# A change to a kernel

A Trainium2 kernel in raw Bass. Each change is traced through the code before it is run; then its result is given, and at the end why.

## The inputs

From the reference program:

~~~python
D_MODEL = 1024
BATCH = 1
SEQ = 1024
DEPTH = 1
CONV_WIDTH = D_MODEL // 2
RWKV_WIDTH = D_MODEL - CONV_WIDTH
RWKV_HEAD = 64
RWKV_HEADS = RWKV_WIDTH // RWKV_HEAD
CONV_K = 31
DECAY_LORA = 64
A_LORA = 64
GATE_LORA = 160
D_FF = 2816
FFN_CONV_K = 3
N_RWKV_IN = 3 * RWKV_WIDTH + DECAY_LORA + A_LORA + GATE_LORA
N_IN = 2 * CONV_WIDTH + N_RWKV_IN
RWKV_SPLITS = (RWKV_WIDTH, 2 * RWKV_WIDTH, 3 * RWKV_WIDTH,
               3 * RWKV_WIDTH + DECAY_LORA, 3 * RWKV_WIDTH + DECAY_LORA + A_LORA)
RMS_EPS = 1e-6
LN_EPS = 1e-5
LNX_EPS = 64e-5
DEPTH_2 = 2
HEAD_DIM = 64
ATTN_WIDTH = D_MODEL
N_Q_HEADS = ATTN_WIDTH // HEAD_DIM
N_KV_HEADS = N_Q_HEADS // 4
Q_PER_KV = N_Q_HEADS // N_KV_HEADS
KV_WIDTH = N_KV_HEADS * HEAD_DIM
WINDOW = 128
ATTN_BLOCK = 128
D_INNER = D_MODEL
SSM_HEAD_DIM = 64
N_SSM_HEADS = D_INNER // SSM_HEAD_DIM
N_SSM_GROUPS = 2
SSM_HEADS_PER_GROUP = N_SSM_HEADS // N_SSM_GROUPS
D_STATE = 128
CONV_WIDTH_2 = 4
CHUNK = 128
RMS_EPS_2 = 1e-5
def setup_inputs(seed=0):
    out = dict(first_inputs(seed))
    for name, value in second_inputs(seed + 1).items():
        if name != "x":
            out[name + "_2"] = value
    return out
def setup_inputs(seed=0):
    import zlib
    import numpy as np
    out = dict(_drawn_inputs(seed))
    spreads = {}
    factors = {'mix_post_g': 3.131,
     'conv_dw_b': 6.601,
     'conv_ln_g': 3.947,
     'conv_ln_b': 8.0,
     'w2': 4.409,
     'k_k': 4.347,
     'k_a': 3.777,
     'lnx_g': 5.781,
     'lnx_b': 8.0,
     'ffn_pre_g': 2.762,
     'ffn_post_g': 3.897,
     'ffn_dw_b': 6.919,
     'conv_b_2': 5.768,
     'd_skip_2': 2.752,
     'ssm_norm_w_2': 8.0,
     'sinks_2': 5.386}
    for name, (base, spread) in spreads.items():
        noise = np.random.default_rng([zlib.crc32(name.encode()), seed]).standard_normal(out[name].shape)
        drawn = base * np.exp(spread * noise) if base else spread * noise
        out[name] = __import__('jax').numpy.asarray(drawn.astype(out[name].dtype))
    for name, factor in factors.items():
        out[name] = (out[name] * factor).astype(out[name].dtype)
    return out
~~~

## The kernel

This version passes the check below. Parts that the changes do not touch are left out, as marked.

~~~python
from collections import namedtuple
from contextlib import ExitStack
import numpy as np
import concourse.bass as bass
from concourse import mybir
F32 = mybir.dt.float32
F32R = mybir.dt.float32r
ACT = mybir.ActivationFunctionType
ALU = mybir.AluOpType
AX = mybir.AxisListType.X
P = 128
T = 1024
D = 1024
TT = T // P
KT = D // P
# ... lines 16 to 20 left out
HD = 64
# ... lines 22 to 33 left out
DI = 1024
SH = DI // HD
SG = 2
# ... lines 37 to 68 left out
    block = (r // BLK) == (n // BLK)
# ... lines 70 to 85 left out
def alloc(m, ctx, name, shape, dtype=F32):
    m.tensors += 1
    return ctx.enter_context(m.nc.sbuf_tensor(f"{name}_sb{m.tensors}", shape, dtype))
# ... lines 89 to 92 left out
    def __init__(self, nc, t):
        self.nc, self.t = nc, t
        self.ctx = ExitStack()
        self.tensors = 0
        self.phases = 0
        self.used = []
# ... lines 99 to 101 left out
    m.PS = m.ctx.enter_context(nc.psum_tensor("PS", [P, 8, 512], F32))
    m.cols = sb("cols", [P, NCOLS])
# ... lines 104 to 106 left out
    m.small = sb("small", [P, 64])
    m.silu_c = sb("silu_c", [P, KT])
    m.HT = None
    m.col = lambda name, k=0, n=1: m.cols[:, COLS[name][0] + k:COLS[name][0] + k + n]
    m.const = lambda name: m.consts[:, CONSTS[name][0]:CONSTS[name][0] + CONSTS[name][1]]
    return m
class Chain:
    def __init__(self, eng, sem):
        self.eng, self.sem, self.n = eng, sem, 0
    def __call__(self, ins):
        self.n += 1
        ins.then_inc(self.sem, 1)
        self.eng.wait_ge(self.sem, self.n)
def phase(m, names):
    m.phases += 1
    handles = [m.nc.alloc_semaphore(f"{n}_{m.phases}") for n in names.split()]
    m.used += handles
    return namedtuple("Signals", names)(*handles)
# ... lines 125 to 130 left out
    def __init__(self, m, s, sub, slots, bank, row):
        self.m, self.s, self.sub, self.slots, self.bank, self.row = m, s, sub, slots, bank, row
        self.k_in = [s.k_in0, s.k_in1, s.k_in2, s.k_in3, s.k_in4, s.k_in5, s.k_in6, s.k_in7]
    def load(self, sp, k):
        at = 3 * D * self.sub
# ... lines 136 to 144 left out
    def move(self, act):
        act.wait_ge(self.s.rows, 1)
        self.m.nc.scalar.copy(self.row, self.m.PS[:, self.bank, :]).then_inc(self.s.rows_out, 1)
# ... lines 148 to 156 left out
        both = m.small[:, 32:32 + 2 * KT]
        turned = m.PS[:, self.bank, :].rearrange("p (c g a) -> p g c a", c=4, g=4)[:, :, :, 0]
# ... lines 159 to 166 left out
def bank2(m, b, rows=P):
    return m.PS[0:rows, 2 * b:2 * b + 2, :].rearrange("p a b -> p (a b)")
# ... lines 169 to 171 left out
    def __init__(self, m, src, norm, HH, HL, X, ev, ada_room=None):
        self.m, self.src, self.norm, self.HH, self.HL = m, src, norm, HH, HL
        self.X, self.ev = X, ev.rearrange("p (a b) -> p a b", a=2)
        self.s = s = phase(m, self.signals + (self.ada_signals if ada_room else ""))
        self.x_in = [s.in0, s.in1, s.in2, s.in3, s.in4, s.in5, s.in6, s.in7]
        self.ada = AdaRows(m, s, norm, ada_room[:-1], KT - 1, ada_room[-1]) if ada_room else None
        self.rstd, self.eps = m.small[:, TT:2 * TT], m.small[:, 2 * TT:2 * TT + 1]
        self.sums = m.small[:, 0:TT]
# ... lines 180 to 184 left out
    def sync(self, sp, first_weights=None):
# ... lines 186 to 276 left out
def half_product(m, pe, WH, WL, HH, HL, bank, half, ready=None):
# ... lines 278 to 285 left out
    nc, t, PS = m.nc, m.t, m.PS
# ... lines 287 to 294 left out
        block = ctx.enter_context(nc.Block())
# ... lines 296 to 303 left out
        rows = width
# ... lines 305 to 307 left out
        pair = lambda n: n % 4
# ... lines 309 to 421 left out
    nc, t, PS = m.nc, m.t, m.PS
    QW = 2 * P
    SLOTS = 3
    with ExitStack() as ctx:
        SQ = alloc(m, ctx, "squares", [P, 2, T])
# ... lines 427 to 438 left out
        block = ctx.enter_context(nc.Block())
        R = lambda q: RKQ[:, q]
        K = lambda q: RKQ[:, CT + q]
        Q = lambda q: RKQ[:, 2 * CT + q]
        eps = m.small[:, 0:1]
        both = m.small[:, 32:32 + 2 * KT]
        rows = lambda g: slice(32 * g, 32 * g + 32)
        part = lambda g: slice(QW * g, QW * (g + 1))
        pair = lambda n: PS[:, 2 * n:2 * n + 2, :].rearrange("p a b -> p (a b)")
        wide = lambda n: PS[:, 2 * n:2 * n + 2, :]
# ... lines 449 to 477 left out
            def spread(n, q, src, sem, count):
                pick = m.const("headpick")[:, q * P:(q + 1) * P]
                for a in range(2):
                    for b in range(2):
                        g = 2 * b + a
                        last = pe.matmul(PS[:, 2 * n + b, part(a)], pick[rows(g)], src[rows(g)], start=True, stop=True)
                    last.then_inc(sem, 1)
                    if a == 0:
                        pe.wait_ge(sem, count)
# ... lines 487 to 583 left out
            def square(q):
                if q >= 2:
                    act.wait_ge(s.ss, q - 1)
                nc.scalar.activation(SQ[:, q % 2], K(q), ACT.Square, scale=m.col("k_k", q)).then_inc(s.sq, 1)
# ... lines 588 to 591 left out
            def exps(q):
                act.wait_ge(s.scan, q + 1)
                act.wait_ge(s.kmod, min(q + 3, CT))
                if q >= 2:
                    act.wait_ge(s.ex_done, q - 1)
                nc.scalar.activation(EX[:, q % 2, 0], CS[:, q], ACT.Exp, scale=DECAY).then_inc(s.ex, 1)
                nc.scalar.activation(EX[:, q % 2, 1], CS[:, q], ACT.Exp, scale=-DECAY).then_inc(s.ex, 1)
# ... lines 599 to 642 left out
        def _(pool):
            pool.wait_ge(s.lnc, 1)
            for q in range(CT):
                nc.gpsimd.tensor_tensor(MIX[:, q], MIX[:, q], LB[:], ALU.subtract).then_inc(s.centred, 1)
# ... lines 647 to 721 left out
    nc, t, PS = m.nc, m.t, m.PS
# ... lines 723 to 731 left out
        S = alloc(m, ctx, "state", [P, 3, CT, HD])
        st = alloc(m, ctx, "stats", [P, 2, 4, RH])
# ... lines 734 to 742 left out
        block = ctx.enter_context(nc.Block())
        state = lambda k, c: S[:, (2 * k + c) % 3]
# ... lines 745 to 759 left out
        plan = []
# ... lines 761 to 778 left out
        plan = [step for _, step in sorted(plan, key=lambda step: round(step[0], 3))]
        count, filled, emptied, before, last_in, done = {"act": 0, "dve": 0}, {}, {}, {}, {}, 0
        for k, g, name, eng, banks in plan:
# ... lines 782 to 793 left out
        def empty(eng, key):
            who, n = emptied[key]
            eng.wait_ge(s.act if who == "act" else s.dve, n)
        every = [(f, par, 4 * par + f, 2 * f + par) for f in range(CT) for par in range(2)]
        half = lambda c: slice(c * CH, (c + 1) * CH)
# ... lines 799 to 801 left out
        def _(sp):
            sp.dma_start(LNX[:, 0], t.lnx_g.to_broadcast([P, CW])).then_inc(s.rows_in, 16)
            sp.dma_start(LNX[:, 1], t.lnx_b.to_broadcast([P, CW])).then_inc(s.rows_in, 16)
# ... lines 805 to 959 left out
            def square(k):
                empty(act, (k, k % 2, "Y"))
                nc.scalar.activation(Y2k(k), Yk(k), ACT.Square).then_inc(s.squared, 1)
            def root(k):
                act.wait_ge(s.varied, k + 1)
                nc.scalar.activation(st[:, k % 2, 1], st[:, k % 2, 1], ACT.Sqrt, scale=1.0 / HD, bias=m.small[:, 0:1]
                                     ).then_inc(s.rooted, 1)
# ... lines 967 to 1118 left out
    nc, t, PS = m.nc, m.t, m.PS
# ... lines 1120 to 1125 left out
        tmp = alloc(m, ctx, "scaled", [P, 2, D])
# ... lines 1127 to 1129 left out
        block = ctx.enter_context(nc.Block())
        ss, rstd, eps = m.small[:, 0:TT], m.small[:, TT:2 * TT], m.small[:, 2 * TT:2 * TT + 1]
        G = TT // 2
# ... lines 1133 to 1225 left out
    nc, t, PS = m.nc, m.t, m.PS
# ... lines 1227 to 1233 left out
        block = ctx.enter_context(nc.Block())
# ... lines 1235 to 1313 left out
def down_projection(m, MID, GM, src, dst, ahead):
    nc, t, PS = m.nc, m.t, m.PS
    SLOTS, LAST = 5, 4
    with ExitStack() as ctx:
# ... lines 1318 to 1323 left out
        X = MID[:, 0:TT]
# ... lines 1325 to 1327 left out
        block = ctx.enter_context(nc.Block())
        ss, base, rstd, eps = (m.small[:, 2 * i * TT:2 * (i + 1) * TT] for i in range(4))
        eps = eps[:, 0:1]
# ... lines 1331 to 1347 left out
        def _(pool):
            for i in range(len(steps)):
                pool.wait_ge(raw_in[i % 2], 16 * (i // 2 + 1))
                if i >= SLOTS:
                    pool.wait_ge(s.used, i - SLOTS + 1)
                nc.gpsimd.tensor_copy(WH[:, i % SLOTS], RAW[:, i % 2]).then_inc(s.whigh, 1)
                pool.wait_ge(s.whigh, i + 1)
                nc.gpsimd.tensor_tensor(WL[:, i % SLOTS], RAW[:, i % 2], WH[:, i % SLOTS], ALU.subtract
                                        ).then_inc(s.split, 1)
# ... lines 1357 to 1385 left out
        def _(act):
# ... lines 1387 to 1410 left out
            for k in range(TT):
# ... lines 1412 to 1416 left out
                nc.scalar.activation(rstd[:, k:k + 1], ss[:, TT + k:TT + k + 1], ACT.Sqrt, scale=1.0 / D,
                                     bias=base[:, k:k + 1]).then_inc(s.rooted, 1)
# ... lines 1419 to 1439 left out
class Ahead:
    def __init__(self, m, raw, layer, w, at):
        self.raw = raw
        self.src = w[:, at:at + P].rearrange("(k p) n -> p k n", p=P)
        self.ahead_in = m.nc.alloc_semaphore(f"ahead_in_{layer}")
    def load(self, sp):
        sp.dma_start(self.raw, self.src).then_inc(self.ahead_in, 16)
class TurnedIn:
    def __init__(self, m, HH, HL):
        self.m, self.HH, self.HL = m, HH, HL
        self.s = phase(m, "turned high low")
    def at(self, n):
        return slice(None), n % KT, slice(n // KT * NH, (n // KT + 1) * NH)
    def tensor(self, pe, half):
        m, s = self.m, self.s
        for n in range(half * KT, half * KT + KT):
# ... lines 1456 to 1461 left out
            last.then_inc(s.turned, 1)
    def ready(self, pe, half, k):
        pe.wait_ge(self.s.low, half * KT + k + 1)
    def scalar(self, act):
        for n in range(2 * KT):
            act.wait_ge(self.s.turned, n + 1)
            self.m.nc.scalar.copy(self.HH[self.at(n)], self.m.PS[:, n % 4, :]).then_inc(self.s.high, 1)
    def vector(self, dve):
        for n in range(2 * KT):
            dve.wait_ge(self.s.high, n + 1)
# ... lines 1472 to 1483 stand in the diff
        sp.dma_start(self.rows[:, 1], self.a_log.to_broadcast([P, SH])).then_inc(self.s.par_in, 16)
    def scalar_raw(self, act):
        s, nc = self.s, self.m.nc
        act.wait_ge(s.par_in, 32)
        nc.scalar.activation(self.rows[:, 1], self.rows[:, 1], ACT.Exp).then_inc(s.e, 1)
        act.wait_ge(s.ab, 1)
        nc.scalar.activation(self.tmp[:, 0], self.DT[:], ACT.Abs).then_inc(s.e, 1)
        act.wait_ge(s.e, 2)
        nc.scalar.activation(self.tmp[:, 1], self.tmp[:, 0], ACT.Exp, scale=-1.0).then_inc(s.e, 1)
    def scalar_sums(self, act):
        s, nc = self.s, self.m.nc
        act.wait_ge(s.sums, 1)
        nc.scalar.activation(self.EI[:], self.sums, ACT.Exp).then_inc(s.ex, 1)
        nc.scalar.mul(self.NA[:], self.sums, -1.0).then_inc(s.acs, 1)
    def scalar_ends(self, act):
        s, nc = self.s, self.m.nc
        act.wait_ge(s.last, 1)
# ... lines 1501 to 1506 stand in the diff
        ax, e, sv, z, poly = (self.tmp[:, i] for i in range(5))
        by_head = lambda ap: ap.rearrange("p (c h) -> p c h", h=SH)
        every = lambda row: row.unsqueeze(1).to_broadcast([P, TT, SH])
        dve.wait_ge(s.par_in, 32)
        v.tensor_tensor(by_head(self.DT[:]), by_head(self.DT[:]), every(self.rows[:, 0]), ALU.add).then_inc(s.ab, 1)
        dve.wait_ge(s.e, 3)
        do(v.tensor_scalar(sv, e, 2.0, None, ALU.add))
        do(v.reciprocal(sv, sv))
        do(v.tensor_tensor(sv, sv, e, ALU.mult))
        do(v.tensor_tensor(z, sv, sv, ALU.mult))
# ... lines 1517 to 1521 left out
        do(v.scalar_tensor_tensor(out=self.DT[:], in0=self.DT[:], scalar=0.0, in1=poly, op0=ALU.max, op1=ALU.add))
        do(v.scalar_tensor_tensor(out=by_head(self.DA[:]), in0=by_head(self.DT[:]), scalar=-1.0,
                                  in1=every(self.rows[:, 1]), op0=ALU.mult, op1=ALU.mult))
        dve.wait_ge(s.acs, 1)
        dve.wait_ge(s.last, 1)
        dve.wait_ge(s.ex, 2)
        v.tensor_tensor(self.DE[:], self.ends, self.NA[:], ALU.add).then_inc(s.ex, 1)
    def tensor_sums(self, pe):
        pe.wait_ge(self.s.chain, 5 + 2 * 7 + 3)
        pe.matmul(self.sums, self.m.const("tri"), self.DA[:], start=True, stop=True).then_inc(self.s.sums, 1)
# ... lines 1532 to 1537 stand in the diff
    with ExitStack() as ctx:
        KH = alloc(m, ctx, "k", [P, 4, T])
        V = alloc(m, ctx, "v", [P, TT, KVW])
# ... lines 1541 to 1543 left out
        ST = alloc(m, ctx, "staged", [P, 2, T])
# ... lines 1545 to 1556 left out
        block = ctx.enter_context(nc.Block())
# ... lines 1558 to 1573 left out
        before = {job: sum(o[0] in ("xbc", "zs") for o in staged[:j] if slot[o] == slot[job])
# ... lines 1575 to 1582 left out
        pair = lambda n: 2 + n % 2
# ... lines 1584 to 1604 left out
        def _(pe):
            def half_tile(n, half):
# ... lines 1607 to 1610 left out
                bank = 2 * pair(n) + half
                cols = slice(half * NH, (half + 1) * NH)
                for k in range(KT):
                    if n == 0:
                        x.ready(pe, half, k)
                    for a, b in ((WH, HH), (WH, HL), (WL, HH)):
                        last = pe.matmul(PS[:, bank, :], a[:, n % 2, k], b[:, k, cols],
                                         start=k == 0 and a is WH and b is HH, stop=k == KT - 1 and a is WL)
                if half:
                    last.then_inc(s.tile, 1)
            def scores(u):
                g, nb = units[u]
# ... lines 1623 to 1629 stand in the diff
                    at, b = (i // 2) * 2 * P, HD * (i % 2)
                    last = pe.matmul(PS[:, 2 * (u % 2) + i % 2, at + lo(nb):at + 2 * P],
                                     QT[b:b + HD, 2 * (g % 2) + i // 2, nb * P:(nb + 1) * P],
# ... lines 1633 to 1635 left out
            def turn(u):
                g, nb = units[u]
                pe.wait_ge(s.probs, u + 1)
                for a in range(2):
                    if a == 0 and nb == 0:
                        pe.sem_inc(s.turned, 1)
# ... lines 1642 to 1718 left out
        def _(act):
# ... lines 1720 to 1727 left out
            def evacuate(n):
# ... lines 1729 to 1755 left out
                else:
                    ch = layer * XT + i
                    nc.scalar.activation(st, src, ACT.Identity, bias=m.col("conv_b_2", ch),
                                         scale=m.col("conv_w_2", ch * CK2 + CK2 - 1)).then_inc(s.tap, 1)
# ... lines 1760 to 1767 left out
            def exps(u):
                g, nb = units[u]
                act.wait_ge(s.neg, u + 1)
                nc.scalar.activation(ES[:, u % 2], ES[:, u % 2], ACT.Exp).then_inc(s.exps, 1)
                for i in range(G4):
                    p = SC[:, u % 2, i, lo(nb):2 * P]
                    nc.scalar.activation(p, p, ACT.Exp, bias=NM[:, u % 2, i:i + 1],
                                         accum_out=DN[:, u % 2, i:i + 1]).then_inc(s.exps, 1)
# ... lines 1776 to 1798 left out
            for u in range(N + 1):
                if u:
                    move0(u - 1)
                if u < N:
                    exps(u)
                evacuate(F + u - 1)
                if u:
                    finish(F + u - 2)
                if u > 1 and u % TT == 1:
# ... lines 1808 to 1813 stand in the diff
        def _(dve):
            do = Chain(dve, s.chain)
            v = nc.vector
            def bias(u):
# ... lines 1818 to 1821 left out
                if u >= 2:
                    dve.wait_ge(s.turned, 2 * (u - 1))
                for i in range(G4):
                    h, at = G4 * g + i, (i // 2) * 2 * P
                    ins = v.tensor_tensor_reduce(
# ... lines 1827 to 1838 left out
            def inverse(u):
# ... lines 1840 to 1842 left out
            def taps(n):
                kind, i = jobs[n]
# ... lines 1845 to 1847 left out
                ch, st = layer * XT + i, ST[:, slot[kind, i]]
                for tap in range(1, CK2):
                    ins = v.scalar_tensor_tensor(out=st[:, tap:T], in0=bank2(m, pair(n))[:, 0:T - tap],
# ... lines 1851 to 1855 left out
            def gate(u):
                g, nb = units[u]
                dve.wait_ge(s.outed, u + 1)
                if nb == 0:
                    free(dve, where["za", 2 * g + 1])
                a = AT[:, 2 * (g % 2):2 * (g % 2) + 2, nb * P:(nb + 1) * P]
                v.tensor_tensor(a, PS[:, 2 * (u % 2), 0:2 * P].rearrange("p (i q) -> p i q", i=2), a, ALU.mult
                                ).then_inc(s.gated, 1)
            x.vector(dve)
            dve.wait_ge(s.small_free, 2)
            step.vector(dve)
            dve.wait_ge(s.sink_in, 16)
            for u in range(N + 1):
                if u < N:
                    bias(u)
                if u:
                    move1(u - 1)
                if u < N:
                    inverse(u)
# ... lines 1875 to 2079 stand in the diff
    Q = 2 * KT
    SLOTS, BACK, LAST = 4, 8, 5
    with ExitStack() as ctx:
# ... lines 2083 to 2086 left out
        WH = alloc(m, ctx, "w_high", [P, SLOTS, NH], F32R)
        WL = alloc(m, ctx, "w_low", [P, SLOTS, NH], F32R)
# ... lines 2089 to 2092 left out
        block = ctx.enter_context(nc.Block())
        sums = m.small[:, 0:2 * TT].rearrange("p (a b) -> p a b", a=2)
        minus_mean, rstd, squares, eps = (m.small[:, i * TT:(i + 1) * TT] for i in range(2, 6))
        eps = eps[:, 0:1]
        X = HT
        tiles = list(range(KT, Q)) + list(range(KT))
# ... lines 2099 to 2209 left out
            def normalise(k):
                dve.wait_ge(s.root, k + 1)
                v.reciprocal(rstd[:, k:k + 1], rstd[:, k:k + 1]).then_inc(s.inverse, 1)
                v.scalar_tensor_tensor(out=X[:, k], in0=X[:, k], scalar=minus_mean[:, k:k + 1], in1=LN[:, 0],
                                       op0=ALU.add, op1=ALU.mult).then_inc(s.chain, 1)
                dve.wait_ge(s.inverse, k + 1)
                dve.wait_ge(s.chain, k + 1)
                v.scalar_tensor_tensor(out=X[:, k], in0=X[:, k], scalar=rstd[:, k:k + 1], in1=LN[:, 1],
                                       op0=ALU.mult, op1=ALU.add).then_inc(s.out, 1)
# ... lines 2219 to 2228 left out
def first_block(m, gate, x_mid, dst, ahead):
    nc, t = m.nc, m.t
    with ExitStack() as whole:
        GM = [gate, on_the_right(m, whole, "gate", [P, D])[:]]
        with ExitStack() as mixing:
            MIX = alloc(m, mixing, "mix", [P, CT, T])
            V = alloc(m, mixing, "values", [P, CT, T])
            with ExitStack() as operands:
# ... lines 2237 to 2239 left out
                RKQ = alloc(m, operands, "rkq", [P, 3 * CT, T])
                with ExitStack() as parts:
                    HH = alloc(m, parts, "h_high", [P, KT, T], F32R)
                    with ExitStack() as early:
                        ADA = alloc(m, early, "ada_rows", [P, KT, T])
                    HL = alloc(m, parts, "h_low", [P, KT, T], F32R)
# ... lines 2246 to 2257 left out
            tiles = [V[:, q] for q in range(CT)] + [MIX[:, q] for q in range(CT)]
            out_projection(m, tiles, t.w_out, GM[0], alloc(m, mixing, "x_tokens", [P, TT, D]), x_mid)
        recycle(m)
        with ExitStack() as ctx:
            MID = alloc(m, ctx, "mid", [P, FT, T])
            with ExitStack() as parts:
                HH, HL = (alloc(m, parts, n, [P, KT, T], F32R) for n in ("h_high", "h_low"))
                up_projection(m, MID, HH, HL, NormedIn(m, x_mid, 1, HH, HL, MID[:, 0:TT], MID[:, TT]))
            down_projection(m, MID, GM[1], x_mid, dst, ahead)
def second_layer(m, i, src, dst, primed, after):
    t = m.t
# ... lines 2269 to 2283 stand in the diff
    between = lambda name: nc.dram_tensor(name, (T, D), F32, kind="Internal").ap()
    x_mid, x1, x2 = between("after_mixing"), between("after_first_block"), between("after_first_layer")
    shared = on_the_right(m, m.ctx, "gate_or_weights", [P, D])[:]
    weights = [Ahead(m, shared.rearrange("p (k n) -> p k n", k=KT), i, t.w_in_2[i], O_K) for i in range(LAYERS)]
    first_block(m, shared, x_mid, x1, weights[0])
    m.HT = alloc(m, m.ctx, "HT_2", [P, KT, T])
# ... lines 2290 to 2327 left out
def kernel(**inputs):
# ... lines 2329 to 2334 left out
    tensors = {
        n: nc.dram_tensor(n, a.shape, _mybir.dt.from_np(a.dtype), kind="ExternalInput").ap()
# ... lines 2337 to 2343 left out
~~~

## The check

Each version is built for the chip and then run in the instruction-level simulator with its race detector on. The run must end, and the outputs must be finite and agree with the reference within bounds. A version can fail by a data race, a semaphore race, a deadlock, NaN or inf, wrong values, a read of memory that it has not written, or a refusal by the build. The simulator fills memory that was never written with NaN and refuses most reads of bytes that still belong to an earlier tile.

## Change 1, to the kernel above

~~~diff
--- before.py
+++ after.py
@@ -1472,12 +1472,12 @@
             self.m.nc.vector.tensor_tensor(self.HL[self.at(n)], self.m.PS[:, n % 4, :], self.HH[self.at(n)],
                                            ALU.subtract).then_inc(self.s.low, 1)
 class StepSizes:
-    def __init__(self, m, ctx, dt_bias, a_log, DT, NA, EI, DE, CD, DA):
-        self.m, self.dt_bias, self.a_log = m, dt_bias, a_log
+    def __init__(self, m, ctx, dt_bias, a_log, DT, NA, EI, DE, CD, DA, rows_d):
+        self.m, self.dt_bias, self.a_log, self.rows_d = m, dt_bias, a_log, rows_d
         self.DT, self.NA, self.EI, self.DE, self.CD, self.DA = DT, NA, EI, DE, CD, DA
         self.rows = alloc(m, ctx, "dt_rows", [P, 2, SH])
         self.tmp = alloc(m, ctx, "dt_tmp", [P, 5, TT * SH])
-        self.s = phase(m, "par_in ab e chain sums acs last ex")
+        self.s = phase(m, "par_in ab e chain sums acs last ex turned row_out")
         self.sums, self.ends = m.PS[:, 0, 0:TT * SH], m.PS[:, 2, 0:TT * SH]
     def sync(self, sp):
         sp.dma_start(self.rows[:, 0], self.dt_bias.to_broadcast([P, SH])).then_inc(self.s.par_in, 16)
@@ -1501,6 +1501,10 @@
         nc.scalar.activation(self.CD[:], self.ends, ACT.Exp).then_inc(s.ex, 1)
         act.wait_ge(s.ex, 3)
         nc.scalar.activation(self.DE[:], self.DE[:], ACT.Exp)
+        act.wait_ge(s.turned, 1)
+        nc.scalar.copy(self.tmp[:, 0], self.m.PS[:, 3, 0:TT * SH]).then_inc(s.ex, 1)
+        act.wait_ge(s.ex, 4)
+        act.dma_start(self.rows_d, self.tmp[:, 0]).then_inc(s.row_out, 16)
     def vector(self, dve):
         s, v = self.s, self.m.nc.vector
         do = Chain(dve, s.chain)
@@ -1532,6 +1536,7 @@
     def tensor_ends(self, pe):
         pe.wait_ge(self.s.acs, 1)
         pe.matmul(self.ends, self.m.const("minus_last"), self.NA[:], start=True, stop=True).then_inc(self.s.last, 1)
+        pe.transpose(self.m.PS[:, 3, 0:TT * SH], self.NA[:], self.m.const("ident")).then_inc(self.s.turned, 1)
 def projections_and_attention(m, layer, w, sinks, HH, HL, x, step, attn_d, xbc_d, gate_d, primed):
     nc, t, PS = m.nc, m.t, m.PS
     G4 = 4
@@ -1623,7 +1628,7 @@
                 if u >= 2:
                     pe.wait_ge(s.gated, u - 1)
                 if u == 1:
-                    pe.wait_ge(step.s.ex, 3)
+                    pe.wait_ge(step.s.ex, 4)
                 if nb == 0:
                     free(pe, where["q", 2 * g + 1])
                 for i in range(G4):
@@ -1808,6 +1813,7 @@
                     store_attention(u // TT - 1)
             store_attention(KVH - 1)
             act.wait_ge(s.stored, 16 * KVH)
+            act.wait_ge(step.s.row_out, 16)
             act.wait_ge(stage[0], 16 * sum(slot[j] == 0 for j in staged if j[0] in ("xbc", "zs")))
             act.wait_ge(stage[1], 16 * sum(slot[j] == 1 for j in staged if j[0] in ("xbc", "zs")))
         @block.vector
@@ -1875,205 +1881,274 @@
                 if u:
                     taps(F + u - 1)
                     gate(u - 1)
-def state_space(m, d_skip, xbc_d, gate_d, DT, DA, NA, EI, DE, CD):
+def state_space(m, d_skip, xbc_d, gate_d, rows_d, DT, A, NA, EI, DE, CD):
     nc, t, PS, HT = m.nc, m.t, m.PS, m.HT
-    BF16 = mybir.dt.bfloat16
     GW = DI // SG
+    SLOTS = 3
     with ExitStack() as ctx:
         SQ = alloc(m, ctx, "gated_squares", [P, KT, P])
-        RS = alloc(m, ctx, "inverse_rms", [P, 2, SG, P])
+        RS = alloc(m, ctx, "inverse_rms", [P, 2, HD])
         XB = alloc(m, ctx, "xbc", [P, XT, T])
         ZS = alloc(m, ctx, "z_gate", [P, KT, T])
-        E = alloc(m, ctx, "decays", [P, SH, P])
-        XS = alloc(m, ctx, "x_by_token", [P, DI])
-        XDT = alloc(m, ctx, "x_dt", [P, DI])
-        XDE = alloc(m, ctx, "x_dt_decayed", [P, DI])
+        E = alloc(m, ctx, "decays", [P, SLOTS, SH, P])
+        XDT = alloc(m, ctx, "x_dt", [P, 2, DI])
+        XDE = alloc(m, ctx, "x_dt_decayed", [P, 2, DI])
         Y = alloc(m, ctx, "y", [P, 2, DI])
-        tmp = alloc(m, ctx, "y_tmp", [P, DI])
-        BC = alloc(m, ctx, "b_and_cb", [P, 512])
-        S = alloc(m, ctx, "state", [P, DI])
-        DS = alloc(m, ctx, "skip_rows", [P, SH])
+        BC = alloc(m, ctx, "b_and_cb", [P, 2, 512])
+        S = alloc(m, ctx, "state", [P, 2, DI])
+        SKIP = alloc(m, ctx, "skip_diagonal", [P, KT, P])
+        skip = alloc(m, ctx, "skip_rows", [P, SH])
         eps = m.small[:, 0:1]
-        identb = ctx.enter_context(nc.sbuf_tensor(f"ident_bf16_{m.phases}", [P, P], BF16))
-        negb = ctx.enter_context(nc.sbuf_tensor(f"neg_bf16_{m.phases}", [P, 4, P], BF16))
-        s = phase(m, "rows_in x_in0 x_in1 z_in pe act dve pool masks m_ready chain y_sum squared inverse normed")
+        s = phase(m, "skip_in row_in0 row_in1 row_in2 x_in0 x_in1 z_in b x yo st yd g ss spread kept cb moved small xdt xde "
+                     "yo_out st_out y gate grown floored exps masked squared rooted inverse normed")
+        row_in = [s.row_in0, s.row_in1, s.row_in2]
         block = ctx.enter_context(nc.Block())
-        order = [("B", "act", 7, 1), ("R0", "act", 4, 1), ("X", "act", 0, 2), ("R1", "act", 5, 1),
-                 ("R2", "act", 4, 1), ("R3", "act", 5, 1), ("G", "dve", 0, 2),
-                 ("YO", "dve", 2, 2), ("ST", "dve", 6, 2), ("SS", "act", 4, 1), ("YD", "dve", 0, 2)]
-        plan = [(c - (name in ("G", "SS")), name, eng, bank, n) for c in range(TT) for name, eng, bank, n in order
-                if name not in ("G", "SS") or c]
-        plan += [(TT - 1, "G", "dve", 0, 2), (TT - 1, "SS", "act", 4, 1)]
-        count, filled, emptied, before, last_in = {"act": 0, "dve": 0}, {}, {}, {}, {}
-        for i, (c, name, eng, bank, n) in enumerate(plan):
-            count[eng] += 1
-            filled[c, name], emptied[c, name] = i + 1, (eng, count[eng])
-            before[c, name] = sorted({last_in[b] for b in range(bank, bank + n) if b in last_in})
-            for b in range(bank, bank + n):
-                last_in[b] = (c, name)
-        def empty(eng, key):
-            who, n = emptied[key]
-            eng.wait_ge(s.act if who == "act" else s.dve, n)
         by_head = lambda ap: ap.rearrange("p (h c) -> p h c", h=SH)
         wide = lambda ap, c: ap[:, c * SH:(c + 1) * SH].unsqueeze(2).to_broadcast([P, SH, HD])
+        cols = lambda c: slice(c * P, (c + 1) * P)
+        X_ST, YO_YD, G_RS = (slice(b, b + 2) for b in (0, 2, 6))
+        heads = lambda pair: PS[:, pair, :].rearrange("p a (h c) -> p (a h) c", c=HD)
+        tiles = lambda pair: PS[:, pair, :].rearrange("p a (b c) -> p (a b) c", b=4)
         @block.sync
         def _(sp):
-            sp.dma_start(DS[:], d_skip.to_broadcast([P, SH])).then_inc(s.rows_in, 16)
-            for cols, sem in ((slice(0, P), s.x_in0), (slice(P, T), s.x_in1)):
-                sp.dma_start(XB[:, :, cols], xbc_d[:, :, cols].rearrange("k p t -> p k t")).then_inc(sem, 16)
+            def rows(c):
+                sp.dma_start(E[:, c % SLOTS], rows_d[c * SH:(c + 1) * SH].unsqueeze(0).to_broadcast([P, SH, P])
+                             ).then_inc(row_in[c % SLOTS], 16)
+            rows(0)
+            sp.dma_start(XB[:, :, 0:P], xbc_d[:, :, 0:P].rearrange("k p t -> p k t")).then_inc(s.x_in0, 16)
+            sp.dma_start(skip[:], d_skip.to_broadcast([P, SH])).then_inc(s.skip_in, 16)
+            rows(1)
+            sp.dma_start(XB[:, :, P:T], xbc_d[:, :, P:T].rearrange("k p t -> p k t")).then_inc(s.x_in1, 16)
+            rows(2)
             sp.dma_start(ZS[:], gate_d.rearrange("k p t -> p k t")).then_inc(s.z_in, 16)
+            for c in range(SLOTS, TT):
+                sp.wait_ge(s.yd, c - SLOTS + 1)
+                rows(c)
         @block.tensor
         def _(pe):
-            pe.wait_ge(s.masks, 3)
+            def b_and_cb(c):
+                if c:
+                    pe.wait_ge(s.moved, c)
+                    pe.wait_ge(s.cb, c)
+                for g in range(SG):
+                    pe.transpose(PS[:, 4, g * P:(g + 1) * P], XB[:, KT + g, cols(c)], m.const("ident"))
+                for g in range(SG):
+                    last = pe.matmul(PS[:, 4, (2 + g) * P:(3 + g) * P], XB[:, KT + g, cols(c)],
+                                     XB[:, KT + SG + g, cols(c)], start=True, stop=True)
+                last.then_inc(s.b, 1)
+            def x_turned(c):
+                if c:
+                    pe.wait_ge(s.st_out, c)
+                for q in range(KT):
+                    last = pe.transpose(PS[:, q // 4, (q % 4) * P:(q % 4 + 1) * P], XB[:, q, cols(c)], m.const("ident"))
+                last.then_inc(s.x, 1)
+            def from_state(c):
+                pe.wait_ge(s.st_out, c)
+                pe.wait_ge(s.y, c)
+                for g in range(SG):
+                    last = pe.matmul(PS[:, 2 + g, :], XB[:, KT + SG + g, cols(c)], S[:, c % 2, g * GW:(g + 1) * GW],
+                                     start=True, stop=True)
+                last.then_inc(s.yo, 1)
+            def to_state(c):
+                pe.wait_ge(s.moved, c + 1)
+                pe.wait_ge(s.xde, c + 1)
+                for g in range(SG):
+                    last = pe.matmul(PS[:, g, :], BC[:, c % 2, g * P:(g + 1) * P], XDE[:, c % 2, g * GW:(g + 1) * GW],
+                                     start=True, stop=True)
+                last.then_inc(s.st, 1)
+            def within(c):
+                pe.wait_ge(s.xdt, c + 1)
+                if c:
+                    pe.wait_ge(s.yo_out, c)
+                else:
+                    pe.wait_ge(s.small, 2)
+                for q in range(KT):
+                    pe.matmul(PS[:, 2 + q // 4, (q % 4) * P:(q % 4 + 1) * P], XB[:, q, cols(c)], SKIP[:, q],
+                              start=q % 4 == 0, stop=False, skip_group_check=True)
+                for h in range(SH):
+                    if h % 8 == 0:
+                        pe.wait_ge(s.masked, 2 * c + h // 8 + 1)
+                    last = pe.matmul(PS[:, 2 + h // 8, (h % 8) * HD:(h % 8 + 1) * HD], E[:, c % SLOTS, h],
+                                     XDT[:, c % 2, h * HD:(h + 1) * HD], start=False, stop=True, skip_group_check=True)
+                last.then_inc(s.yd, 1)
+            def y_turned(c):
+                pe.wait_ge(s.y, c + 1)
+                if c:
+                    pe.wait_ge(s.normed, c)
+                for q in range(KT):
+                    last = pe.transpose(PS[:, 6 + q // 4, (q % 4) * P:(q % 4 + 1) * P],
+                                        Y[:, c % 2, q * P:(q + 1) * P], m.const("ident"))
+                last.then_inc(s.g, 1)
+            def square_sums(c):
+                pe.wait_ge(s.squared, c + 1)
+                if c:
+                    pe.wait_ge(s.rooted, c)
+                for q in range(KT // SG):
+                    for r in range(4):
+                        g, a = r // 2, r % 2
+                        last = pe.matmul(PS[32 * r:32 * r + 32, 5, 0:HD], m.const("ones")[:, 0:32],
+                                         SQ[:, g * (KT // SG) + q, a * HD:(a + 1) * HD], start=q == 0,
+                                         stop=q == KT // SG - 1)
+                last.then_inc(s.ss, 1)
+            def spread(c):
+                pe.wait_ge(s.inverse, c + 1)
+                for a in range(2):
+                    for g in range(SG):
+                        r = slice(32 * (2 * g + a), 32 * (2 * g + a) + 32)
+                        last = pe.matmul(PS[:, 6 + g, a * HD:(a + 1) * HD], m.const("headpick")[r, 0:P], RS[r, c % 2],
+                                         start=True, stop=True)
+                    last.then_inc(s.spread, 1)
+                    if a == 0:
+                        pe.wait_ge(s.spread, 2 * c + 1)
             pe.wait_ge(s.x_in0, 16)
-            for c, name, eng, bank, n in plan:
-                if (c, name) == (1, "B"):
-                    pe.wait_ge(s.x_in1, 16)
-                for key in before[c, name]:
-                    empty(pe, key)
-                B = PS[:, bank, :]
-                cols = slice(c * P, (c + 1) * P)
-                if name == "X":
-                    for q in range(KT):
-                        last = pe.transpose(PS[:, bank + q // 4, (q % 4) * P:(q % 4 + 1) * P], XB[:, q, cols],
-                                            m.const("ident"))
-                elif name == "B":
-                    for g in range(SG):
-                        pe.transpose(B[:, g * P:(g + 1) * P], XB[:, KT + g, cols], m.const("ident"))
-                    for g in range(SG):
-                        last = pe.matmul(B[:, (2 + g) * P:(3 + g) * P], XB[:, KT + g, cols],
-                                         XB[:, KT + SG + g, cols], start=True, stop=True)
-                elif name[0] == "R":
-                    r = int(name[1])
-                    pe.matmul(B, identb[:], negb[:].rearrange("p a b -> p (a b)"), start=True, stop=False,
-                              skip_group_check=True)
-                    for i in range(4):
-                        at = c * SH + 4 * r + i
-                        last = pe.matmul(B[:, i * P:(i + 1) * P], DA[:, at:at + 1].to_broadcast([P, P]),
-                                         m.const("tri"), start=False, stop=i == 3, skip_group_check=True)
-                elif name == "G":
-                    pe.wait_ge(s.y_sum, c + 1)
-                    for q in range(KT):
-                        last = pe.transpose(PS[:, bank + q // 4, (q % 4) * P:(q % 4 + 1) * P],
-                                            Y[:, c % 2, q * P:(q + 1) * P], m.const("ident"))
-                elif name == "SS":
-                    pe.wait_ge(s.squared, c + 1)
-                    for g in range(SG):
-                        for q in range(KT // SG):
-                            last = pe.matmul(B[:, g * P:(g + 1) * P], m.const("ones"), SQ[:, g * (KT // SG) + q],
-                                             start=q == 0, stop=q == KT // SG - 1)
-                elif name == "YO":
-                    if c:
-                        empty(pe, (c - 1, "ST"))
-                    for g in range(SG):
-                        last = pe.matmul(PS[:, bank + g, :], XB[:, KT + SG + g, cols], S[:, g * GW:(g + 1) * GW],
-                                         start=True, stop=True)
-                elif name == "ST":
-                    empty(pe, (c, "B"))
-                    pe.wait_ge(s.pool, 3 * c + 3)
-                    for g in range(SG):
-                        last = pe.matmul(PS[:, bank + g, :], BC[:, g * P:(g + 1) * P], XDE[:, g * GW:(g + 1) * GW],
-                                         start=True, stop=True)
-                elif name == "YD":
-                    pe.wait_ge(s.m_ready, 4 * c + 4)
-                    for h in range(SH):
-                        last = pe.matmul(PS[:, bank + h // 8, (h % 8) * HD:(h % 8 + 1) * HD], E[:, h],
-                                         XDT[:, h * HD:(h + 1) * HD], start=True, stop=True)
-                last.then_inc(s.pe, 1)
+            b_and_cb(0)
+            x_turned(0)
+            for c in range(TT):
+                if c >= 2:
+                    spread(c - 2)
+                if c:
+                    from_state(c)
+                if c < TT - 1:
+                    to_state(c)
+                if c:
+                    y_turned(c - 1)
+                within(c)
+                if c + 1 < TT:
+                    if c == 0:
+                        pe.wait_ge(s.x_in1, 16)
+                    b_and_cb(c + 1)
+                    x_turned(c + 1)
+                if c:
+                    square_sums(c - 1)
+            spread(TT - 2)
+            y_turned(TT - 1)
+            square_sums(TT - 1)
+            spread(TT - 1)
         @block.scalar
         def _(act):
-            def squares(c):
-                empty(act, (c, "G"))
+            def move(c):
+                act.wait_ge(s.b, c + 1)
+                if c >= 2:
+                    act.wait_ge(s.st, c - 1)
+                nc.scalar.copy(BC[:, c % 2, 0:2 * P], PS[:, 4, 0:2 * P]).then_inc(s.moved, 1)
+            def exps(c):
+                e = E[:, c % SLOTS]
+                act.wait_ge(row_in[c % SLOTS], 16 * (c // SLOTS + 1))
+                for h in range(SH):
+                    at = c * SH + h
+                    nc.scalar.activation(e[:, h], e[:, h], ACT.Relu, bias=A[:, at:at + 1]).then_inc(s.floored, 1)
+                act.wait_ge(s.floored, SH * (c + 1))
+                nc.scalar.activation(e, e, ACT.Exp, scale=-1.0).then_inc(s.exps, 1)
+            def square(c):
+                act.wait_ge(s.gate, c + 1)
                 if c:
-                    act.wait_ge(s.pe, filled[c - 1, "SS"])
-                nc.scalar.activation(SQ[:], HT[:, :, c * P:(c + 1) * P], ACT.Square).then_inc(s.squared, 1)
-            for c, name, eng, bank, n in plan:
-                if eng != "act":
-                    continue
-                if name == "SS":
-                    squares(c)
-                act.wait_ge(s.pe, filled[c, name])
-                B = PS[:, bank, :]
-                both = bank2(m, bank // 2)
-                if name == "X":
-                    if c:
-                        act.wait_ge(s.pool, 3 * c)
-                    ins = nc.scalar.copy(XS[:], both)
-                elif name == "B":
-                    ins = nc.scalar.copy(BC[:], B)
-                elif name[0] == "R":
-                    for i in range(4):
-                        h = 4 * int(name[1]) + i
-                        ins = nc.scalar.activation(E[:, h], B[:, i * P:(i + 1) * P], ACT.Exp,
-                                                   bias=NA[:, c * SH + h:c * SH + h + 1])
-                elif name == "SS":
-                    if c >= 2:
-                        act.wait_ge(s.normed, c - 1)
-                    ins = nc.scalar.activation(RS[:, c % 2], B[:, 0:SG * P].rearrange("p (g n) -> p g n", g=SG),
-                                               ACT.Sqrt, scale=1.0 / GW, bias=eps)
-                ins.then_inc(s.act, 1)
-        @block.gpsimd
-        def _(pool):
-            pool.wait_ge(s.rows_in, 16)
-            v = nc.gpsimd
+                    act.wait_ge(s.ss, c)
+                nc.scalar.activation(SQ[:], HT[:, :, cols(c)], ACT.Square).then_inc(s.squared, 1)
+            def root(c):
+                act.wait_ge(s.ss, c + 1)
+                if c >= 2:
+                    act.wait_ge(s.spread, 2 * c - 2)
+                nc.scalar.activation(RS[:, c % 2], PS[:, 5, 0:HD], ACT.Sqrt, scale=1.0 / GW, bias=eps).then_inc(s.rooted, 1)
+            act.wait_ge(s.kept, 1)
+            exps(0)
+            move(0)
             for c in range(TT):
-                empty(pool, (c, "X"))
                 if c:
-                    pool.wait_ge(s.pe, filled[c - 1, "YD"])
-                v.tensor_tensor(by_head(XDT[:]), by_head(XS[:]), wide(DT, c), ALU.mult).then_inc(s.pool, 1)
-                if c >= 2:
-                    pool.wait_ge(s.pe, filled[c - 2, "G"])
-                v.tensor_tensor(by_head(Y[:, c % 2]), by_head(XS[:]), DS[:].unsqueeze(2).to_broadcast([P, SH, HD]),
-                                ALU.mult).then_inc(s.pool, 1)
-                pool.wait_ge(s.pool, 3 * c + 1)
-                v.tensor_tensor(by_head(XDE[:]), by_head(XDT[:]), wide(DE, c), ALU.mult).then_inc(s.pool, 1)
+                    square(c - 1)
+                if c + 1 < TT:
+                    exps(c + 1)
+                    move(c + 1)
+                if c:
+                    root(c - 1)
+            square(TT - 1)
+            root(TT - 1)
         @block.vector
         def _(dve):
             v = nc.vector
-            do = Chain(dve, s.chain)
-            v.tensor_copy(identb[:], m.const("ident")).then_inc(s.masks, 1)
-            v.tensor_copy(negb[:], m.const("neg_up").unsqueeze(1).to_broadcast([P, 4, P])).then_inc(s.masks, 1)
+            def masked(c):
+                dve.wait_ge(s.b, c + 1)
+                if c >= 2:
+                    dve.wait_ge(s.masked, 2 * c - 2)
+                v.tensor_tensor(BC[:, c % 2, 2 * P:4 * P].rearrange("p (g n) -> p g n", g=SG),
+                                PS[:, 4, 2 * P:4 * P].rearrange("p (g n) -> p g n", g=SG),
+                                m.const("tri").unsqueeze(1).to_broadcast([P, SG, P]), ALU.mult).then_inc(s.cb, 1)
+            def weigh(c):
+                dve.wait_ge(s.exps, c + 1)
+                dve.wait_ge(s.cb, c + 1)
+                for g in range(SG):
+                    e = E[:, c % SLOTS, 8 * g:8 * g + 8]
+                    cb = BC[:, c % 2, (2 + g) * P:(3 + g) * P].unsqueeze(1).to_broadcast([P, SH // SG, P])
+                    v.tensor_tensor(e, e, cb, ALU.mult).then_inc(s.masked, 1)
+            def inputs(c):
+                dve.wait_ge(s.x, c + 1)
+                if c >= 2:
+                    dve.wait_ge(s.yd, c - 1)
+                v.tensor_tensor(by_head(XDT[:, c % 2]), heads(X_ST), wide(DT, c), ALU.mult).then_inc(s.xdt, 1)
+                v.tensor_tensor(by_head(XDE[:, c % 2]), heads(X_ST), wide(DE, c), ALU.mult).then_inc(s.xde, 1)
+            def gate(c):
+                dve.wait_ge(s.g, c + 1)
+                if c == 0:
+                    dve.wait_ge(s.z_in, 16)
+                v.tensor_tensor(HT[:, :, cols(c)], tiles(G_RS), ZS[:, :, cols(c)], ALU.mult).then_inc(s.gate, 1)
+            def invert(c):
+                dve.wait_ge(s.rooted, c + 1)
+                v.reciprocal(RS[:, c % 2], RS[:, c % 2]).then_inc(s.inverse, 1)
+            def normalise(c):
+                dve.wait_ge(s.spread, 2 * c + 2)
+                h = HT[:, :, cols(c)].rearrange("p (g k) n -> p g k n", g=SG)
+                v.tensor_tensor(h, h, PS[:, G_RS, 0:P].unsqueeze(2).to_broadcast([P, SG, KT // SG, P]), ALU.mult
+                                ).then_inc(s.normed, 1)
             v.memset(eps, RMS_EPS_2)
-            v.memset(S[:], 0.0).then_inc(s.masks, 1)
-            dve.wait_ge(s.rows_in, 16)
-            def gate(c):
-                dve.wait_ge(s.z_in, 16)
-                dve.wait_ge(s.pe, filled[c, "G"])
-                v.tensor_tensor(HT[:, :, c * P:(c + 1) * P],
-                                PS[:, 0:2, :].rearrange("p a (b c) -> p (a b) c", b=4),
-                                ZS[:, :, c * P:(c + 1) * P], ALU.mult).then_inc(s.dve, 1)
-            def normalise(c):
-                empty(dve, (c, "SS"))
-                v.reciprocal(RS[:, c % 2], RS[:, c % 2]).then_inc(s.inverse, 1)
-                dve.wait_ge(s.inverse, c + 1)
-                h = HT[:, :, c * P:(c + 1) * P].rearrange("p (g k) n -> p g k n", g=SG)
-                v.tensor_tensor(h, h, RS[:, c % 2].unsqueeze(2).to_broadcast([P, SG, KT // SG, P]), ALU.mult
-                                ).then_inc(s.normed, 1)
+            v.tensor_scalar(A[:], NA[:], -1.0, None, ALU.mult).then_inc(s.kept, 1)
+            v.tensor_tensor(DE[:], DE[:], DT[:], ALU.mult).then_inc(s.kept, 1)
+            dve.wait_ge(s.skip_in, 16)
+            for a in range(2):
+                half = slice(a * HD, (a + 1) * HD)
+                v.tensor_tensor(SKIP[half], m.const("ident")[half].unsqueeze(1).to_broadcast([HD, KT, P]),
+                                skip[half].rearrange("p (q a) -> p a q", a=2)[:, a].unsqueeze(2).to_broadcast([HD, KT, P]),
+                                ALU.mult).then_inc(s.small, 1)
+            masked(0)
+            dve.wait_ge(s.kept, 2)
+            inputs(0)
+            weigh(0)
             for c in range(TT):
-                for r in range(4):
-                    empty(dve, (c, "B"))
-                    empty(dve, (c, f"R{r}"))
-                    cb = BC[:, (2 + r // 2) * P:(3 + r // 2) * P].unsqueeze(1).to_broadcast([P, 4, P])
-                    v.tensor_tensor(E[:, 4 * r:4 * r + 4], E[:, 4 * r:4 * r + 4], cb, ALU.mult).then_inc(s.m_ready, 1)
+                y = Y[:, c % 2]
+                if c:
+                    dve.wait_ge(s.yo, c)
+                    if c >= 2:
+                        dve.wait_ge(s.g, c - 1)
+                    v.tensor_tensor(by_head(y), heads(YO_YD), wide(EI, c), ALU.mult).then_inc(s.yo_out, 1)
+                    if c < TT - 1:
+                        v.tensor_tensor(by_head(S[:, (c + 1) % 2]), by_head(S[:, c % 2]), wide(CD, c), ALU.mult
+                                        ).then_inc(s.grown, 1)
+                if c >= 2:
+                    normalise(c - 2)
+                if c < TT - 1:
+                    dve.wait_ge(s.st, c + 1)
+                    after = S[:, (c + 1) % 2]
+                    if c:
+                        dve.wait_ge(s.grown, c)
+                        v.tensor_tensor(after, after, PS[:, X_ST, :].rearrange("p a b -> p (a b)"), ALU.add
+                                        ).then_inc(s.st_out, 1)
+                    else:
+                        v.tensor_copy(after, PS[:, X_ST, :].rearrange("p a b -> p (a b)")).then_inc(s.st_out, 1)
                 if c:
                     gate(c - 1)
-                pair = lambda b: PS[:, b:b + 2, :].rearrange("p a (h c) -> p (a h) c", c=HD)
-                y = by_head(Y[:, c % 2])
-                dve.wait_ge(s.pe, filled[c, "YO"])
-                v.tensor_tensor(by_head(tmp[:]), pair(2), wide(EI, c), ALU.mult).then_inc(s.dve, 1)
-                do(v.tensor_tensor(by_head(S[:]), by_head(S[:]), wide(CD, c), ALU.mult))
-                dve.wait_ge(s.dve, emptied[c, "YO"][1])
-                dve.wait_ge(s.pool, 3 * c + 2)
-                do(v.tensor_tensor(Y[:, c % 2], Y[:, c % 2], tmp[:], ALU.add))
-                dve.wait_ge(s.pe, filled[c, "ST"])
-                v.tensor_tensor(S[:], S[:], PS[:, 6:8, :].rearrange("p a b -> p (a b)"), ALU.add).then_inc(s.dve, 1)
-                dve.wait_ge(s.pe, filled[c, "YD"])
-                v.tensor_tensor(y, y, pair(0), ALU.add).then_inc(s.dve, 1)
-                dve.wait_ge(s.dve, emptied[c, "YD"][1])
-                v.sem_inc(s.y_sum, 1)
+                dve.wait_ge(s.yd, c + 1)
                 if c:
-                    normalise(c - 1)
+                    dve.wait_ge(s.yo_out, c)
+                    v.tensor_tensor(by_head(y), by_head(y), heads(YO_YD), ALU.add).then_inc(s.y, 1)
+                else:
+                    v.tensor_copy(by_head(y), heads(YO_YD)).then_inc(s.y, 1)
+                if c + 1 < TT:
+                    masked(c + 1)
+                    inputs(c + 1)
+                    weigh(c + 1)
+                if c:
+                    invert(c - 1)
+            normalise(TT - 2)
             gate(TT - 1)
+            invert(TT - 1)
             normalise(TT - 1)
 def mix_and_norm(m, layer, w, ln_g, ln_b, attn_d, src, dst, ahead):
     nc, t, PS, HT = m.nc, m.t, m.PS, m.HT
@@ -2269,15 +2344,16 @@
     row = lambda ap: ap[i:i + 1]
     scratch = lambda name, tiles: m.nc.dram_tensor(f"{name}_{i}", (tiles, P, T), F32, kind="Internal").ap()
     attn_d, xbc_d, gate_d = scratch("attn", KT), scratch("xbc", XT), scratch("gate", KT)
+    rows_d = m.nc.dram_tensor(f"running_sums_{i}", (TT * SH, P), F32, kind="Internal").ap()
     with ExitStack() as whole:
         DT, DA, NA, EI, DE, CD = (alloc(m, whole, n, [P, TT * SH]) for n in ("dt", "dta", "na", "ei", "de", "cd"))
         with ExitStack() as ctx:
             HH, HL = (alloc(m, ctx, n, [P, KT, T], F32R) for n in ("x_high", "x_low"))
             x = TurnedIn(m, HH, HL)
-            step = StepSizes(m, ctx, row(t.dt_bias_2), row(t.a_log_2), DT, NA, EI, DE, CD, DA)
+            step = StepSizes(m, ctx, row(t.dt_bias_2), row(t.a_log_2), DT, NA, EI, DE, CD, DA, rows_d)
             projections_and_attention(m, i, t.w_in_2[i], row(t.sinks_2), HH, HL, x, step, attn_d, xbc_d, gate_d,
                                       primed)
-        state_space(m, row(t.d_skip_2), xbc_d, gate_d, DT, DA, NA, EI, DE, CD)
+        state_space(m, row(t.d_skip_2), xbc_d, gate_d, rows_d, DT, DA, NA, EI, DE, CD)
     mix_and_norm(m, i, t.w_out_2[i], row(t.ln_g_2), row(t.ln_b_2), attn_d, src, dst, after)
 def hybrid_kernel(nc, t):
     m = make(nc, t)
~~~

### Trace

1. Hunks in order.
   - `StepSizes`: takes `rows_d`; new semaphores `turned`, `row_out`.
   - `scalar_ends`: copies PSUM bank 3 to `tmp[:, 0]` (`ex` to 4), then a DMA to `rows_d`.
   - `tensor_ends`: a transpose of `NA` into bank 3.
   - `scores`: at `u == 1` waits for `ex` 4. The ACT tail waits for `row_out` 16.
   - `state_space`: rewritten. `E` has 3 slots; `XDT`, `XDE`, `BC`, `S` have two; `SKIP` is new; GpSimd is dropped. X/ST use banks 0-1, YO/YD 2-3, B/CB 4, SS 5, G/spread 6-7.
   - `second_layer`: allocates `running_sums_{i}` and passes it on.

2. Is bank 3 free for the transpose? TurnedIn last uses it at n=15. DVE runs `x.vector(dve)` before `step.vector(dve)`, and PE reaches `tensor_ends` through `chain`, `sums` and `acs`, so those reads are over. `half_tile` uses banks 4-7. `scores(0)` uses banks 0-1 and `scores(1)` banks 2-3, after `ex` 4. The increments of `ex` are EI 1, CD 2, DE 3, copy 4. The printed accesses are ordered; the placement of `turn` is left out.

3. Is `tmp[:, 0]` still wanted when overwritten? DVE's last polynomial operations are in `chain`, which PE waits for before `sums`; ACT follows. The DMA waits for `ex` 4, and `row_out` 16 is awaited before the block ends. `rows_d` is [128,128], matching the source. Row 16c+h holds -sums over tokens, written before `state_space` reads it.

4. Space. In KiB: SQ 4, RS 0.5, XB 48, ZS 32, E 24, XDT 8, XDE 8, Y 8, BC 4, S 8, SKIP 4, skip 0.06, about 148.6. HT adds 32, the six step arrays 3, the shared gate 4: about 188 before constants and columns, whose sizes are left out. About 208 is usable, so this leaves some 20 KiB. The semaphore total cannot be formed because `recycle` is left out.

5. Decay algebra. `A = -NA` is the running sum. The row holds -sum(t); Relu with bias sum(s) gives max(sum(s)-sum(t), 0); Exp with scale -1 gives exp(sum(t)-sum(s)) for t >= s and 1 elsewhere. `masked` multiplies CB[s,t] by `tri`, which is one for s <= t since it makes the running sums. No overflow can arise. `DE*DT` once, times x, equals the old `XDT*DE`.

6. Row slots. `rows(3)` waits for `yd` 1, the last read of slot 0; `exps(3)` waits for `row_in0` 32. `rows(7)` waits for `yd` 5, and slot 1 was last used by c=4. The count of 16 cannot be met early by the second load, which hangs on `yd`.

7. `within`: does the flag pattern lose sums? In bank 2, q=0 starts and clears the whole bank's bits; q=1..3 find clear bits and overwrite; heads 0..7 add at (h%8)*64. Bank 3 does the same from q=4. By the Trainium skill's PSUM page, a write without the first flag overwrites clear elements and adds on set ones. `SKIP[half]` uses skip[2q+a] on partitions 64a.., which is head 2q+a. `small` 2 and `masked` 2c+1, 2c+2 cover the operands.

8. Banks 0-3 by hand. c=0: `to_state(0)` waits `xde` 1, so both reads of X are over. `x_turned(1)` waits `st_out` 1. `from_state(1)` waits `st_out` 1 and `y` 1. `within(1)` waits `yo_out` 1. c=6: `st_out` reaches 7; c=7 makes no ST, and `from_state(7)` needs exactly 7. These banks are ordered.

9. State. c=0 copies ST into S[1]. c=1: S[0] = S[1]*CD, `grown` 1 awaited, plus ST. DVE's read of S[1] follows its own write through `yo` 1, which PE gives after `st_out` 1. At c=2 S[1] is rewritten after `yo` 2, past the read by `from_state(1)`. No NaN is read because c=0 skips `from_state`.

10. Double buffers. `inputs(2)` waits `yd` 1, and PE's in-order matmuls cover XDE too. `move(2)` waits `st` 1. Y at c=2 waits `g` 1. `masked(2)` waits `masked` 2. All release the right trip.

11. Norm. `square_sums` writes four 32-partition quadrants of bank 5, each starting at q=0. Quadrant 2g+a holds 32 equal rows for group g, token half a. `spread` picks from those rows with `headpick`; its definition is left out, but with equal rows a single pick suffices. Row tiles sharing bank 6 (a=0, a=1) are separated by a wait for `spread` 2c+1. `root(2)` waits `spread` 2; `y_turned(c)` waits `normed` c. `normalise` reads banks 6-7 columns 0:128 after 2c+2. The second start clears bits only, so half a=0 stays.

12. c=1: PE needs `y` 1 (from DVE's c=0 trip), then g 1, gate 1, squared 1, ss 1 at the end of PE's trip, rooted 1, inverse 1, spread(0) at c=2. Before ss, PE's `b_and_cb(2)` needs `moved` 2 and `cb` 2, given by ACT's and DVE's c=0 trips; `x_turned(2)` needs `st_out` 2, which precedes DVE's `invert(0)`. ACT's `move(2)` needs `b` 3, given before ss. Tail: inverse 7, spread 14, normed 7, g 8, gate 8, squared 8, ss 8, rooted 8, inverse 8, spread 16. It ends.

13. `eps` has no increment of its own. DVE sets it before the operation that raises `kept` to 1, which ACT awaits; the DVE queue is strict FIFO and later semaphores from several rounds precede `root(0)`.

14. Bank 4: `move(c)` on ACT reads columns 0:256 and `masked(c)` on DVE reads 256:512, both only after `b` c+1. Nothing orders these two reads. The Trainium skill's PSUM page says that reads by two engines of one bank and quadrant at the same time collide on the chip. For the check, no bytes are shared and neither access writes the bank; PE's rewrite waits for both `moved` and `cb`. Whether the detector counts two reads as a conflict is not shown by any printed line. At c=0 they tend to be apart, since ACT has seventeen activations before `move(0)`; later trips may overlap. This stays the open risk.

15. Weighing. Values, counts and slot releases hold on every trip walked, and no certain fault was found. The riskiest access is the split read of bank 4: against PE it is closed by `pe.wait_ge(s.moved, c)` and `pe.wait_ge(s.cb, c)`, between ACT and DVE it is closed by nothing. The forecast is a pass, with a bank conflict as the main alternative.

Verdict before the run: it passes the check (chance of passing: 66 in 100).

### Result

The version failed with a data race.

~~~text
PsumBankConflict: PSUM bank conflict (core 0): Activation READ(PS) and the earlier DVE READ(PS) both use PSUM bank 4, partitions 0-31, and nothing orders them: the earlier instruction is DVE instruction #1242 and engine Activation is only synchronized with DVE instructions through #1238.
Prior Instruction I-15945 : DVE TensorTensor wait:S[b_12]>=1 out=[dt.float32@b_and_cb_sb98_set+256:[[1024, 128], [1, 256]]] in=[dt.float32@PS_set+2304:[[4096, 128], [1, 256]], dt.float32@consts_sb2_set+1280:[[2752, 128], [0, 2], [1, 128]]] op=AluOpType.mult  update:S[cb_12]++1
Current Instruction I-15737 : ACT TensorCopy wait:S[b_12]>=1 out=[dt.float32@b_and_cb_sb98_set:[[1024, 128], [1, 256]]] in=[dt.float32@PS_set+2048:[[4096, 128], [1, 256]]]  update:S[moved_12]++1
~~~

## Trying a fix

Step 14 found it. Activation's read at `PS_set+2048` is `move(0)`; DVE #1242 at `PS_set+2304` is `masked(0)`. ACT knows DVE only through #1238, the `kept` 1 operation. A wait in `move` for `cb` must order the two reads on every trip.

~~~diff
--- before.py
+++ after.py
@@ -2029,4 +2029,5 @@
             def move(c):
                 act.wait_ge(s.b, c + 1)
+                act.wait_ge(s.cb, c + 1)
                 if c >= 2:
                     act.wait_ge(s.st, c - 1)
~~~

`cb` c+1 is raised by the DVE read itself, so each `move(c)` follows `masked(c)`. PE rewrites bank 4 only after `moved`. No cycle arises: `masked(c + 1)` needs `b` c+2 and `yd` c+1, neither of which needs `moved` c+2. Banks 5 and 6-7 pass between engines through `rooted`, `gate`, `spread` and `normed`. Space is unchanged. The remaining risk is a later fault hidden by this early stop. Chance of passing: 85 in 100.

The patched version passed the check.

The pass bears out the repair: with `act.wait_ge(s.cb, c + 1)` each ACT copy out of bank 4 follows DVE's read, and the added wait closes no cycle. The patched version was not run on a chip. It cures the fault and keeps the whole change. It gives up the overlap of the two reads, and `root(c - 1)`, queued behind `move(c + 1)`, now also waits for `masked(c + 1)`. The printed lines show no second place to mend.

## Why change 1 failed

The deciding rule is in the Trainium skill's PSUM page: two engines may not touch one bank and 32-partition quadrant at the same time, reads against reads included. Disjoint columns do not help, and a common wait for `s.b` releases both readers without ordering them.

In the old kernel the B and CB products had one reader in PSUM. ACT copied the whole bank with `nc.scalar.copy(BC[:], B)`, and DVE took CB from `BC` in SBUF.

A chip would be harmed whenever the reads overlap: that page measured ScalarE-read with VectorE-read raising the collision error, mostly with wrong data. How often this kernel's reads would overlap is not known.

The trace in hindsight. Step 14 found the exact pair, said that "Nothing orders these two reads", and cited the PSUM page's collision rule. It then set the finding aside with "no bytes are shared and neither access writes the bank" and called the detector's view unknown. The forecast of a pass leaned on the unchecked idea that the race detector goes by bytes and by writes. The check fails a version for a data race, and the page says that reads against reads collide, so the finding should have decided the case.

The remark that the reads at c=0 "tend to be apart" behind seventeen activations counts correctly, but it is about timing. The detector asks for an order, and it reported the c=0 pair. Step 15 repeated the error by forecasting a pass while writing that the pair "is closed by nothing".

The passing run of the patched version, with one added wait, agrees with what steps 6, 8 and 12 say of slot releases, `st_out` 7 and the absence of a cycle. The 148.6 KiB of step 4 also holds on a recount.

To carry over. When a change lets two of PE, ACT and DVE use one PSUM bank in the same 32-partition quadrant, look for semaphores that order the two accesses, even if both only read and their columns are disjoint. A common wait on a third engine's increment does not order them.
